# A change to a kernel

A Trainium2 kernel in raw Bass. Each change is traced through the code before it is run; then its result is given, and at the end why.

## The inputs

From the reference program:

~~~python
D_MODEL = 1024
BATCH = 1
SEQ = 256
DEPTH = 2
GRID_W = 64
CTX_LEN = 256
N_EVEN = (DEPTH + 1) // 2
N_ODD = DEPTH // 2
HEAD_DIM = 64
ATTN_HEADS = 8
KV_HEADS = 2
GQA_GROUP = ATTN_HEADS // KV_HEADS
WINDOW = 128
ATTN_BLOCK = 128
ROPE_BASE = 10000.0
GMLP_GROUPS = 8
GMLP_DIM = 64
CHUNK = 128
Q_W = ATTN_HEADS * HEAD_DIM
KV_W = KV_HEADS * HEAD_DIM
A_W = GMLP_GROUPS * GMLP_DIM
IN_W = Q_W + 2 * KV_W + 2 * A_W
MIX_W = Q_W + A_W
POOL_WINDOWS = (2, 4, 8, 16)
POOL_GROUPS = 4
POOL_DIM = D_MODEL // POOL_GROUPS
PEER_HEADS = 8
PEER_NKEYS = 128
PEER_EXPERTS = PEER_NKEYS * PEER_NKEYS
PEER_TOPK = 16
PEER_DKEY = 256
PEER_DHALF = PEER_DKEY // 2
PEER_BLOCK = 128
N_MOD = 6
EPS = 1e-6
N_HEADS = D_MODEL // HEAD_DIM
SB_HEADS = N_HEADS // 4
DIL_HEADS = N_HEADS - SB_HEADS
DIL_PATTERNS = ((128, 1), (512, 4), (2048, 16))
DIL_GROUP_HEADS = DIL_HEADS // len(DIL_PATTERNS)
OUT_WIDTH = (SB_HEADS + DIL_GROUP_HEADS) * HEAD_DIM
BLOCK = 128
N_BUCKETS = 32
D_FF = 2816
def setup_inputs(seed=0):
    out = dict(first_inputs(seed))
    for name, value in second_inputs(seed + 1).items():
        if name != "x":
            out[name + "_2"] = value
    return out
def setup_inputs(seed=0):
    import zlib
    import numpy as np
    out = dict(_drawn_inputs(seed))
    spreads = {}
    factors = {'norm1_g': 3.052,
     'attn_sink': 64.0,
     'gmlp_b_s': 4.895,
     'pool_scale': 5.198,
     'attn_q_norm_2': 8.0,
     'attn_k_norm_2': 8.0,
     'rw_w1_2': 8.0,
     'rw_w2_2': 8.0,
     'rw_a0_2': 2.88,
     'rw_a1_2': 3.211,
     'rw_a2_2': 3.201,
     'rw_kk_2': 28.752,
     'rw_lnx_b_2': 23.297,
     'rw_lnx_g_2': 2.943}
    for name, (base, spread) in spreads.items():
        noise = np.random.default_rng([zlib.crc32(name.encode()), seed]).standard_normal(out[name].shape)
        drawn = base * np.exp(spread * noise) if base else spread * noise
        out[name] = __import__('jax').numpy.asarray(drawn.astype(out[name].dtype))
    for name, factor in factors.items():
        out[name] = (out[name] * factor).astype(out[name].dtype)
    return out
~~~

## The kernel

This version passes the check below. Parts that the changes do not touch are left out, as marked.

~~~python
import contextlib
import numpy as np
import concourse.bass as bass
from concourse import mybir
F32 = mybir.dt.float32
U32 = mybir.dt.uint32
F32R = mybir.dt.float32r
ALU = mybir.AluOpType
ACT = mybir.ActivationFunctionType
AX = mybir.AxisListType.X
P = 128
SEQ = 256
NT = SEQ // P
D = 1024
KD = D // P
# ... lines 16 to 18 left out
HD = 64
# ... lines 20 to 23 left out
GROUPS = 8
# ... lines 25 to 30 left out
BLK = 256
# ... lines 32 to 36 left out
TRIANGLE = 3 * P
RH = 16
C = 32
CH = P // C
SLOTS = 6
# ... lines 42 to 57 left out
    inv = np.power(np.float32(10000.0), -np.arange(quarter, dtype=np.float32) / np.float32(quarter))
# ... lines 59 to 85 left out
    half = N_BUCKETS // 2
# ... lines 87 to 103 left out
        self.sem, self.n = nc.alloc_semaphore(name), 0
    def up(self, ins, by=1):
        ins.then_inc(self.sem, by)
        self.n += by
        return self.n
class Kit:
    def __init__(self, nc, dram):
        self.nc, self.dram, self.counts, self.taken = nc, dram, {}, 0
        self.bank = [nc.alloc_psum_tensor(f"bank{i}", [P, 512], F32) for i in range(8)]
        self.step = {e: Count(nc, f"{e}_step") for e in ("dve", "act", "pool")}
# ... lines 114 to 120 left out
    def dve(self, ins):
        self.nc.vector.wait_ge(self.step["dve"].sem, self.step["dve"].up(ins))
    def pool(self, ins):
        self.nc.gpsimd.wait_ge(self.step["pool"].sem, self.step["pool"].up(ins))
    def act(self, ins):
        self.nc.scalar.wait_ge(self.step["act"].sem, self.step["act"].up(ins))
    def roots(self, act, jobs):
        ready, made = self.count("variance_ready"), self.count("root_made")
        for i, (dst, src) in enumerate(jobs):
            act.wait_ge(ready.sem, made.n + 1)
            made.up(self.nc.scalar.activation(dst, src, ACT.Sqrt))
    def keep_clock(self, bank, times, cols=slice(0, 512)):
        for _ in range(times):
            self.nc.tensor.matmul(bank[:, cols], self.busy[:, 0:P], self.busy[:, cols], start=True, stop=True)
    def load(self, eng, dst, src, slow=False):
        self.count("loaded").up(eng.dma_start(dst, src, allow_slow_non_contiguous=slow), 16)
class Weights:
    def __init__(self, kit):
        nc = kit.nc
        self.ring = nc.alloc_sbuf_tensor("weight_ring", [P, SLOTS, 2048], F32)
# ... lines 141 to 167 left out
        self.kit, self.dram = kit, dram
# ... lines 169 to 179 left out
        self.at = {"multiply": 0, "add": 0, "fetch": 0, "accumulate": 0, "half": HALF_SLOTS}
# ... lines 181 to 302 left out
def opening(kit, dram, rows, bias, xc, hcT, x_hi, x_lo, junk, sc, gains, first_halves):
# ... lines 304 to 307 left out
    copied, made = kit.count("first_part_copied"), kit.count("first_columns_sb_lowered")
# ... lines 309 to 316 left out
    with kit.sb("ss", [P, 3, 2 * NT]) as ss, kit.sb("first_rows", [P, 2, BLK]) as part, \
# ... lines 318 to 393 left out
        def _(dve):
# ... lines 395 to 422 left out
            dve.wait_ge(made.sem, 2)
# ... lines 424 to 446 left out
def first_block(kit, dram, rows, vec, bias, shared):
# ... lines 448 to 454 left out
    with contextlib.ExitStack() as stack:
# ... lines 456 to 469 left out
        heads = late[:, 0:NT * nqk * HD].rearrange("p (t n) -> p t n", t=NT)
# ... lines 471 to 485 left out
        bank = lambda b: kit.bank[b % 2][:, :].rearrange("p (t n) -> p t n", t=2)
# ... lines 487 to 491 left out
        with nc.Block() as block:
# ... lines 493 to 749 left out
            def _(dve):
# ... lines 751 to 831 left out
                def add_gated(j):
                    dve.wait_ge(W.multiplied, b0 + nb + j + 1)
                    cols = slice(j * BLK, (j + 1) * BLK)
# ... lines 835 to 919 left out
def experts(kit, dram, rows, vec, late_bias, shared):
# ... lines 921 to 938 left out
        for hh in range(first, PH):
# ... lines 940 to 976 left out
    with kit.sb("rows", [P, ROW_SLOTS, 2 * D]) as ring, kit.sb("keysT", [P, 2, P]) as keysT, \
# ... lines 978 to 994 left out
        wide = kit.hT[:].rearrange("p k n -> p (k n)")
# ... lines 996 to 1096 left out
        def _(pe):
# ... lines 1098 to 1127 left out
            def spread_row(n):
# ... lines 1129 to 1137 left out
                rowed.up(nc.tensor.matmul(kit.bank[3][:, :], kit.ones[here, 0:P], stage[here, :], start=True, stop=True,
                                          tile_position=(32 * (part + n % 2), 0)))
# ... lines 1140 to 1153 left out
            def pool(T):
                pe.wait_ge(normed.sem, n0 + (3 if T else 5))
                W.wait(pe, b_bands)
                parts = ((mixed, 1), (edge_normed, 0)) if T else ((h[:, 0], 0), (mixed, 1))
                for k in range(KD):
                    for i, (a, s) in enumerate(parts):
                        mm = nc.tensor.matmul(kit.bank[k // 4][:, k % 4 * P:(k % 4 + 1) * P], a[:, k * P:(k + 1) * P],
                                              bands[:, k // 2, s, T * P:(T + 1) * P], start=(i == 0), stop=(i == 1))
                    if k % 4 == 3:
                        pooled.up(mm)
# ... lines 1164 to 1268 left out
        def _(act):
# ... lines 1270 to 1325 left out
            for j, (L, hh, T, k, kind) in enumerate(slots):
# ... lines 1327 to 1443 left out
                if j in NEXT_HIGH_AT:
# ... lines 1445 to 1447 left out
                    nc.scalar.copy((w_high, x_high)[i], W.ring[:, (b_next + i) % SLOTS, :]).then_inc(high_made.sem, 1)
# ... lines 1449 to 1453 left out
        def _(dve):
            step = kit.step["dve"]
# ... lines 1456 to 1463 left out
            def route(g):
# ... lines 1465 to 1468 left out
                for T in tiles:
                    dve.wait_ge(copied.sem, c0 + q + 1)
                    top16s(kit, dve, [(top[:, T, s], itop[:, T, s], sc[:, T, s], spare[:, T, s], 0) for s in range(2)])
                    dve.wait_ge(step.sem, step.n)
# ... lines 1473 to 1475 left out
                for T in tiles:
                    made = step.up(nc.vector.tensor_tensor(
# ... lines 1478 to 1480 left out
                    dve.wait_ge(step.sem, step.n)
# ... lines 1482 to 1516 left out
            def finish(T, last, factor):
                dve.wait_ge(summed.sem, su0 + last + 1)
                for half, bank in enumerate(sums(last)):
                    cols = slice(half * 512, (half + 1) * 512)
                    made = nc.vector.tensor_tensor(out[:, cols], bank[:, :], factor[:, cols], ALU.mult)
# ... lines 1522 to 1530 left out
            def mix(T):
# ... lines 1532 to 1535 left out
                for i in range(2):
                    cols = slice(i * 512, (i + 1) * 512)
                    made = nc.vector.tensor_tensor(out[:, cols], kit.bank[2 + i][:, :], pool_scale[:, cols], ALU.mult)
# ... lines 1539 to 1555 left out
            for j, (L, hh, T, k, kind) in enumerate(slots):
# ... lines 1557 to 1629 left out
                if c == 6:
                    inverse(0, 5)
                    made = modulate(h[:, 0], 0, gain1, shift1)
# ... lines 1633 to 1697 left out
def top16s(kit, dve, jobs):
    nc = kit.nc
    step = kit.step["dve"]
    last = [n for _, _, _, _, n in jobs]
    for stage in range(5):
        for j, (values, indices, data, spare, _) in enumerate(jobs):
            if last[j]:
                dve.wait_ge(step.sem, last[j])
# ... lines 1706 to 1728 left out
        self.squares, self.root, self.factor, self.half = (factors[:, i] for i in range(4))
        self.wide, self.spread = wide, spread
    def block(self, kit, g):
        return kit.weights.ring[:, g % SLOTS, :], self.high[g % SPLIT_SLOTS], self.low[g % SPLIT_SLOTS]
class Turn:
    def __init__(self, kit, halves, gain, banks, pieces, behind=True):
        self.kit, self.halves, self.gain, self.banks, self.pieces, self.behind = kit, halves, gain, banks, pieces, behind
# ... lines 1736 to 1751 left out
        for T, k in self.pieces[i]:
# ... lines 1753 to 1766 left out
    def square(self, act, T, junk):
        if self.behind:
            act.wait_ge(self.added.sem, self.a0 + max(i for i, piece in enumerate(self.pieces) if any(t == T for t, _ in piece)) + 1)
        self.kit.act(self.kit.nc.scalar.activation(junk, self.kit.x[:, T], ACT.Square, accum_out=self.halves.squares[:, T:T + 1]))
    def root(self, act):
        self.kit.nc.scalar.activation(self.halves.root, self.halves.squares, ACT.Sqrt, scale=1.0 / D, bias=self.kit.eps) \
# ... lines 1773 to 1775 left out
        ins = self.kit.nc.vector.reciprocal(self.halves.factor, self.halves.root)
# ... lines 1777 to 1784 left out
class SplitBlocks:
    def __init__(self, kit, halves, nb):
        self.kit, self.halves, self.nb, self.b0 = kit, halves, nb, kit.weights.used
# ... lines 1788 to 1796 left out
    def make_high(self, act, b, reg=None):
# ... lines 1798 to 1801 left out
        self.kit.nc.scalar.copy(hi, w).then_inc(self.high_made.sem, 1)
# ... lines 1803 to 1806 left out
class FeedForward(SplitBlocks):
# ... lines 1808 to 1813 left out
        self.scaled, self.silued, self.ready, self.steps, self.placed, self.spread, self.done = (
            kit.count(n) for n in ("cat_written_gate_scaled", "silued", "cat_low_hidden_ready", "projected_hidden_steps", "factor_placed", "factor_spread",
                                   "mod_sum_added_quarter_summed"))
# ... lines 1817 to 1845 left out
    def up_products(self, pe, f, reg=None, late=None):
        nc, W, halves = self.kit.nc, self.kit.weights, self.halves
        for v in range(2):
            b = self.up_block(f, v)
            self.wait(pe, self.split.sem, self.p0 + b + 1, reg, 6)
            if f > 1 or f == 1 and not self.apart:
                self.wait(pe, self.steps.sem, self.m0 + 4 * (f - 1) + v + 1, reg, 8)
            elif f == 1 and self.spread_bank in (2 * v, 2 * v + 1):
                pe.wait_ge(self.steps.sem, self.m0 + 1)
            w_hi, w_lo = self.shaped(b, KD)
            order = [(s, k) for k in range(KD) for s in range(2)] if f == 0 else [(s, k) for s in range(2) for k in range(KD)]
            for s, k in order:
# ... lines 1858 to 1862 left out
                cols = slice(s * P, (s + 1) * P)
# ... lines 1864 to 1867 left out
    def down_product(self, pe, f, T, half, last=False):
# ... lines 1869 to 1878 left out
        for T in range(NT):
# ... lines 1880 to 1883 left out
        kit, nc = self.kit, self.kit.nc
        self.up_products(pe, 0, late=late)
        pe.wait_ge(self.placed.sem, self.pl0 + 1)
        for T in range(NT):
# ... lines 1888 to 1933 left out
        kit, nc, halves = self.kit, self.kit.nc, self.halves
        dve.wait_ge(self.turn.factored.sem, self.turn.f0 + 1)
        nc.vector.tensor_scalar(halves.half, halves.factor, 0.5, None, ALU.mult)
        for T in range(NT):
            ins = nc.vector.tensor_scalar(halves.spread[:, T, :], kit.ident, halves.factor[:, T:T + 1], None, ALU.mult)
        ins.then_inc(self.placed.sem, 1)
    def scale_gate(self, dve, f, reg=None):
# ... lines 1941 to 1947 left out
        self.wait(dve, self.steps.sem, self.m0 + 4 * f + 1, reg, 8)
        nc.vector.tensor_tensor(gate, gate, self.halves.wide.unsqueeze(1).to_broadcast([P, 2, SEQ]), ALU.mult) \
            .then_inc(self.scaled.sem, 1)
    def lift_low(self, act, f, v, reg=None):
        self.wait(act, self.kit.weights.multiplied, self.b0 + self.up_block(f, v) + 1, reg, 6)
        if v == 1 and f > 0:
            self.wait(act, self.steps.sem, self.m0 + 4 * (f - 1) + 3, reg, 8)
# ... lines 1955 to 1958 left out
    def join(self, dve, f, v, out, reg):
# ... lines 1960 to 1963 left out
        ins.then_inc(self.steps.sem, 1)
    def make_hidden(self, dve, f, reg=None):
# ... lines 1966 to 1969 left out
        self.wait(dve, self.steps.sem, self.m0 + 4 * f + 2, reg, 8)
        self.wait(dve, self.silued.sem, self.s0 + f + 1, reg, 2)
        nc.vector.tensor_tensor(self.gate[:, f % 2], self.gate[:, f % 2], self.lift[:], ALU.mult).then_inc(self.steps.sem, 1)
        self.wait(dve, self.steps.sem, self.m0 + 4 * f + 3, reg, 8)
        nc.vector.tensor_copy(flat(self.hid), self.gate[:, f % 2]).then_inc(self.steps.sem, 1)
        self.wait(dve, self.steps.sem, self.m0 + 4 * f + 4, reg, 8)
# ... lines 1976 to 1995 left out
        T, half = q % 2, q // 2
# ... lines 1997 to 2001 left out
        return self.kit.nc.vector.scalar_tensor_tensor(out=xs, in0=self.kit.bank[4 + 2 * T + half][:, :],
                                                       scalar=self.halves.half[:, T:T + 1], in1=xs, op0=ALU.mult, op1=ALU.add)
def halves_of(kit, stack, shared=()):
# ... lines 2005 to 2029 left out
        for T, k in [(T, k) for k in range(KD) for T in range(NT)] if b == 0 else [(T, k) for T in range(NT) for k in range(KD)]:
# ... lines 2031 to 2042 left out
        for T in range(NT):
# ... lines 2044 to 2048 left out
        for T in range(NT):
# ... lines 2050 to 2053 left out
class Attention:
# ... lines 2055 to 2060 left out
        self.kit, self.halves, self.project = kit, halves, project
# ... lines 2062 to 2065 left out
        self.steps, self.mask = sb("steps", [P, 3, P], F32R), sb("mask", [P, TRIANGLE], F32R)
        self.sq = sb("sq", [P, 8, HD])
        self.st, self.gmax, self.rows = sb("st", [P, 3, 8]), sb("gmax", [P, 8, DIL_GROUPS]), sb("rows", [P, 4, 8])
# ... lines 2069 to 2088 left out
        self.at = {}
# ... lines 2090 to 2098 left out
    def side(self, j):
        return slice(j % 2 * HD, (j % 2 + 1) * HD)
# ... lines 2101 to 2106 left out
    def issue(self, sp):
        kit = self.kit
        kit.load(sp, self.gains[:, 0:2], kit.dram["head_gains"])
        scratch = kit.dram["bias_scratch"]
# ... lines 2111 to 2139 left out
        for hh in range(SB_HEADS):
# ... lines 2141 to 2149 left out
        bank = self.kit.bank[hh % 2]
        after, ones, ident = (self.steps[:, i] for i in range(3))
# ... lines 2152 to 2165 left out
        bank = self.kit.bank[self.SCORE_BANKS[n % 4]]
# ... lines 2167 to 2170 left out
    def mix(self, pe, n):
# ... lines 2172 to 2175 left out
        for kt in range(NT):
            v_high, v_low = (v[:, kt, g, j // 2 * P:(j // 2 + 1) * P] for v in (self.v_high, self.v_low))
            queries, cols = slice(kt * P, SEQ), slice(kt * SEQ, (kt + 2) * P if kt == 0 else TRIANGLE)
# ... lines 2179 to 2182 left out
    def stick_mix(self, pe):
        for hh in range(SB_HEADS):
            pe.wait_ge(self.exped.sem, self.at["exped"] + 8 + hh + 1)
            out = self.kit.bank[1][self.side(hh), hh // 2 * SEQ:(hh // 2 + 1) * SEQ]
            for kt in range(NT):
                cols = slice(0, SEQ) if kt == 0 else slice(SEQ, TRIANGLE)
# ... lines 2189 to 2212 left out
        for hh in range(SB_HEADS):
# ... lines 2214 to 2216 left out
        for hh in range(SB_HEADS):
# ... lines 2218 to 2220 left out
        for hh in range(SB_HEADS):
# ... lines 2222 to 2233 left out
        for hh in range(SB_HEADS):
# ... lines 2235 to 2247 left out
    def prepare(self, dve, l0):
        nc, kit = self.kit.nc, self.kit
# ... lines 2250 to 2253 left out
        nc.vector.tensor_tensor(self.gains[:, 2:3], self.gains[:, 0:1], self.gains[:, 1:2], ALU.mult).then_inc(self.made.sem, 1)
    def squares(self, dve, i):
        nc, kit = self.kit.nc, self.kit
# ... lines 2257 to 2262 left out
        nc, kit = self.kit.nc, self.kit
# ... lines 2264 to 2282 left out
        nc, kit = self.kit.nc, self.kit
# ... lines 2284 to 2292 left out
        self.kit.nc.vector.scalar_tensor_tensor(out=lg, in0=z, scalar=0.0, in1=lg, op0=ALU.max, op1=ALU.add).then_inc(self.softened.sem, 1)
# ... lines 2294 to 2313 left out
def second_block_start(kit, dram, shared):
# ... lines 2315 to 2320 left out
    made = kit.count("columns_ready")
    m0 = made.n
    made.n += 1
    with contextlib.ExitStack() as stack:
# ... lines 2325 to 2342 left out
        with nc.Block() as block:
# ... lines 2344 to 2401 left out
            def _(act):
# ... lines 2403 to 2417 left out
                act.wait_ge(made.sem, m0 + 1)
# ... lines 2419 to 2432 left out
                for i in range(project.nb):
# ... lines 2434 to 2441 left out
                    if 1 <= i <= 8:
                        if i == 1:
                            act.wait_ge(attention.made.sem, attention.at["made"] + 1)
# ... lines 2445 to 2474 left out
            def _(dve):
# ... lines 2476 to 2491 left out
                nc.vector.tensor_tensor(gain[:], kit.gains[:, 0], kit.gains[:, 6], ALU.mult).then_inc(made.sem, 1)
                dve.wait_ge(made.sem, m0 + 1)
# ... lines 2494 to 2572 left out
    with sb("R", [P, NT, D]) as R:
        with sb("K", [P, NT, D]) as K, sb("V", [P, NT, D]) as V, sb("A", [P, NT, D]) as A, \
                sb("KK", [P, NT, D]) as KK, sb("G", [P, NT, D]) as G, sb("bonus", [P, NT, RH]) as bonus, \
# ... lines 2576 to 2583 left out
def project_mixes(kit, dram, R, K, V, A, KK, L, G, rs):
# ... lines 2585 to 2601 left out
    made, squared, ready, rooted = (kit.count(n) for n in ("keys_raw", "keys_squared", "variance_ready", "root_made"))
    m0 = rooted.n
    with kit.sb("mix_high", [P, 2, KD, SEQ], F32R) as x_hi, kit.sb("mix_low", [P, 2, KD, SEQ], F32R) as x_lo, \
# ... lines 2605 to 2645 left out
        def _(act):
# ... lines 2647 to 2667 left out
            for b in range(1, nb + slots):
# ... lines 2669 to 2681 left out
                if b == nb - 1:
                    for T in range(NT):
                        act.wait_ge(made.sem, T + 1)
# ... lines 2685 to 2745 left out
def heads(a):
    return a.rearrange("p (h d) -> p h d", d=HD)
def wide(row, n=HD):
    return row.unsqueeze(2).to_broadcast([P, row.shape[1], n])
def wkv(kit, dram, R, K, V, A, KK, L, G, wide_in, rows, chunks, Kd, turned1, twa, tgb, st, bonus, PC):
    nc, W = kit.nc, kit.weights
    CT, NS, HALF = NT * CH, NT * RH, 8 * HD
    rate = float(np.exp(-0.5))
    chunk = lambda c: slice(c * C, (c + 1) * C)
    other = lambda c: chunk(c + 1 - c % 2 * 2)
    pair = lambda c: slice(c // 2 * 2 * C, c // 2 * 2 * C + 2 * C)
    side = lambda hh: slice(hh % 2 * HD, (hh % 2 + 1) * HD)
    cols = lambda hh: slice(hh * HD, (hh + 1) * HD)
    by_tile = lambda a: a.rearrange("p (t n) -> p t n", t=NT)
    slot = lambda i: W.ring[:, (i + SLOTS // 2) % SLOTS, :]
    up, down, before, rest = (by_tile(slot(i)) for i in (3, 1, 2, 0))
    Ad, XE, XO, WU, KN = up, up, L, rest, rest
    own = lambda c: XE if c % 2 == 0 else XO
# ... lines 2764 to 2768 left out
    ln, g2, g2b, tg = turned1[:].rearrange("p a k n -> p a (k n)"), Kd[:, 0], Kd[:, 1], twa
    xw, xa = (a[:].rearrange("p t (a n) -> p (t a) n", n=SEQ) for a in (A, L))
    scratch = by_tile(slot(4))
    KV = W.ring[:, SLOTS // 2 + 1:SLOTS // 2 + 3, :].rearrange("p s (c n) -> p (s c) n", c=4)
    XT, terms = (slot(4)[:, i * C * C:(i + 1) * C * C].rearrange("p (j t) -> p j t", j=C) for i in range(2))
    sy = slot(5)[:, 0:C * C].rearrange("p (j t) -> p j t", j=C)
    inv = slot(5)[:, C * C:2 * C * C].rearrange("p (u t) -> p u t", t=C)
# ... lines 2776 to 2789 left out
    k_state, a_state, bonus_read = (kit.count(n) for n in ("k_state", "a_state", "bonus_products"))
    within, within_out, kv, kv_out = (kit.count(n) for n in ("within_made", "within_copied", "kv_made", "kv_copied"))
    made, made_act, made_dve = kit.count("w_made"), kit.count("w_copied_act"), kit.count("w_copied_dve")
    read, filled, written, grown, shown = (kit.count(n) for n in ("state_read", "u_filled", "state_products", "state_grown", "state_shown"))
    shared, drained, first_done = kit.count("u_shared"), kit.count("shares_drained"), kit.count("first_tile_done")
    with kit.sb("arT", [P, NT, 2 * KD, 5, C]) as arT, \
# ... lines 2796 to 2817 left out
                count.up(eng((KT if name == "k" else BT)[T][:, k:k + 4], plain(bank)))
        def wait_placed(eng, j, half):
            if (j, half) in on_act:
                eng.wait_ge(placed.sem, on_act.index((j, half)) + 1)
            else:
# ... lines 2823 to 2829 stand in the diff
        quarter = lambda a, q: a[:, q // 2, q % 2 * 512:(q % 2 + 1) * 512]
        steps = [(n, n // CH, n % CH) for n in range(CT)]
        @block.sync
        def _(sp):
            for i, row in enumerate((dram["rw_ka_2"], dram["rw_rk_2"].rearrange("e h d -> e (h d)"))):
                rows_in.up(sp.dma_start(rows[:, i], bcast(row, D)), 16)
            rows_in.up(sp.dma_start(chunks[:], dram["chunks"]), 16)
            for T in range(NT):
                sp.wait_ge(within_out.sem, 4 * (T + 1))
                sp.wait_ge(masked_k.sem, 2 * NT)
                for c in range(CH):
                    own_in.up(sp.dma_start(GV[chunk(c), T], own(c)[other(c), T]), 16)
            for i, name in enumerate(("rw_lnx_g_2", "rw_lnx_b_2")):
                late_in.up(sp.dma_start(ln[:, i], bcast(dram[name], D)), 16)
            sp.wait_ge(bonus_read.sem, NT)
            late_in.up(sp.dma_start(g2, dram["rw_g2_2"][0, 0:P]), 16)
# ... lines 2846 to 2852 stand in the diff
        def _(pe):
            pe.wait_ge(low_in.sem, 32)
            for k in range(KD):
                mw = nc.tensor.matmul(kit.bank[0][0:64, 0:SEQ], w1in[:, k], xw[:, k], start=(k == 0), stop=(k == KD - 1))
                ma = nc.tensor.matmul(kit.bank[1][64:P, 0:SEQ], a1in[:, k], xa[:, k], start=(k == 0), stop=(k == KD - 1))
# ... lines 2858 to 2860 left out
            for T in range(NT):
                tokens = slice(T * P, (T + 1) * P)
# ... lines 2863 to 2879 left out
            def flip(j):
                name, T = jobs[j]
                src, sem = {"r": (R, r_scaled), "a": (Ad, a_scaled), "kk": (KK, kk_scaled), "k": (Kd, k_scaled)}[name]
# ... lines 2883 to 2935 left out
            for T in range(NT):
                pe.wait_ge(k_state.sem, T + 1)
                pe.wait_ge(within_out.sem, 4 * (T + 1))
                for hh in range(RH):
                    for c in range(CH):
                        mm = nc.tensor.matmul(kit.bank[own_banks[T][c]][side(hh), hh // 2 * HD:(hh // 2 + 1) * HD], K[chunk(c), T, cols(hh)],
                                              V[chunk(c), T, cols(hh)], start=True, stop=True, tile_position=(c * C, hh % 2 * HD))
                kv.up(mm)
            def w2(T, b, halves=(0, 1)):
                for half in halves:
                    for hh in range(8 * half, 8 * half + 8):
                        for c in range(CH):
                            mm = nc.tensor.matmul(kit.bank[b + half][chunk(c), hh % 8 * HD:(hh % 8 + 1) * HD],
# ... lines 2949 to 2961 stand in the diff
                        pe.wait_ge((made_act, made_dve)[g].sem, 1)
                    else:
                        pe.wait_ge(filled.sem, 4 * (T * CH + c - 1) + 2 * g + 2)
                    for hh in range(8 * g, 8 * g + 8):
                        mm = nc.tensor.matmul(kit.bank[4 + g][side(hh), hh % 8 // 2 * HD:(hh % 8 // 2 + 1) * HD], A[chunk(c), T, cols(hh)],
                                              WU[chunk(c), T, cols(hh)], start=True, stop=True, tile_position=(c * C, hh % 2 * HD))
# ... lines 2968 to 3027 stand in the diff
            for half in range(2):
                share(1, half, (CH - 1,))
            pe.wait_ge(innered.sem, 6)
            pe.wait_ge(late_in.sem, 16 * 7)
            pe.wait_ge(shown.sem, 4 * (CT - 1))
            for i in range(2):
                half = slice(i * 512, (i + 1) * 512)
                for T in range(NT):
                    nc.tensor.matmul(kit.bank[2 * T + i][:, :], tg[:, T * P:(T + 1) * P], g2[:, half], start=True, stop=False)
                for j in range(4):
                    to = slice(j % 2 * 64, j % 2 * 64 + 64)
# ... lines 3039 to 3042 left out
        def _(act):
# ... lines 3044 to 3079 left out
                exps(rest, T, 2 + 2 * T, -1.0, 5 + 2 * T)
            act.wait_ge(summed.sem, 9)
            exped.up(nc.scalar.activation(PC[:].rearrange("p k t c -> p (k t c)"), kit.bank[2][:, 0:KD * CT], ACT.Exp, scale=-rate))
            for T in range(NT):
                for half in range(2):
                    act.wait_ge(within.sem, 2 * T + half + 1)
# ... lines 3086 to 3092 stand in the diff
            def evacuate(n, dst, src):
# ... lines 3094 to 3101 stand in the diff
                    act.wait_ge(grown.sem, 2 * n - 1 + g)
# ... lines 3103 to 3121 stand in the diff
                act.wait_ge(centred.sem, c0 + T + 1)
                squared.up(nc.scalar.activation(K[:, T], R[:, T], ACT.Square))
                act.wait_ge(ready.sem, m0 + T + 1)
                rooted.up(nc.scalar.activation(st[:, T, 3], st[:, T, 2], ACT.Sqrt))
        @block.vector
        def _(dve):
            step, add, mul = kit.dve, ALU.add, ALU.mult
            tt, stt = nc.vector.tensor_tensor, nc.vector.scalar_tensor_tensor
# ... lines 3130 to 3186 left out
            for i in range(C - 1):
                n, later = C - 1 - i, XT[:, 0:i + 1, i + 1:]
                step(tt(terms[:, 0:i + 1, 0:n], XT[:, 0:i + 1, i].unsqueeze(2).to_broadcast([P, i + 1, n]),
                        sy[:, i, i + 1:].unsqueeze(1).to_broadcast([P, i + 1, n]), mul))
                ins = tt(later, later, terms[:, 0:i + 1, 0:n], add)
                step(ins)
                if i in (4, 10):
                    mask(GK, P, 2 * NT, masked_k, i // 10, 0 if i == 10 else 6)
                if i == 14:
                    for T in range(NT):
                        dve.wait_ge(exped.sem, 12 + 2 * T)
                        k_state.up(tt(K[:, T], K[:, T], rest[:, T], mul))
# ... lines 3199 to 3205 stand in the diff
            def grow(n):
                for g in range(2):
                    if n:
                        dve.wait_ge(carried.sem, 2 * (n - 1) + g + 1)
# ... lines 3210 to 3242 stand in the diff
                centred.up(tt(heads(R[:, T]), heads(R[:, T]), wide(st[:, T, 0]), ALU.subtract))
            def variance(T):
                dve.wait_ge(squared.sem, c0 + T + 1)
                step(nc.vector.tensor_reduce(st[:, T, 1], heads(K[:, T]), AX, add))
                ready.up(nc.vector.tensor_scalar(st[:, T, 2], st[:, T, 1], 1.0 / HD, GN_EPS, mul, add))
            def normalise(T):
                dve.wait_ge(rooted.sem, m0 + T + 1)
                step(nc.vector.reciprocal(st[:, T, 3], st[:, T, 3]))
                step(tt(heads(R[:, T]), heads(R[:, T]), wide(st[:, T, 3]), mul))
                step(tt(R[:, T], R[:, T], ln[:, 0], mul))
                step(tt(R[:, T], R[:, T], V[:, T], add))
            def apply_gate(T):
                for i in range(2):
# ... lines 3256 to 3262 stand in the diff
            for i in range(2):
                h = slice(i * HALF, (i + 1) * HALF)
                dve.wait_ge(shared.sem, 5 + i)
                ins = tt(R[:, 1, h], Y[:, 1, h], kit.bank[6 + i][:, :], add)
            step(ins)
# ... lines 3268 to 3274 left out
        def _(pool):
            cleared.up(nc.gpsimd.memset(XT, 0.0))
            pool.wait_ge(cleared.sem, 1)
            cleared.up(nc.gpsimd.memset(slot(4)[:, 0:C * C:C + 1], 1.0))
            pool.wait_ge(within_out.sem, 4 * NT)
            cleared.up(nc.gpsimd.memset(Y[chunk(0), 0, :], 0.0))
            gtt = nc.gpsimd.tensor_tensor
            pool.wait_ge(kv_out.sem, CT)
            for n in range(1, CT - 1):
                for g in range(2):
# ... lines 3285 to 3302 stand in the diff
    t0, i0, o0 = turned.n, high.n, low.n
    jobs = [(T, k) for T in range(NT) for k in (0, 4)]
    turned.n += len(jobs)
    high.n += len(jobs)
    low.n += len(jobs)
    with contextlib.ExitStack() as stack:
# ... lines 3309 to 3319 left out
        with nc.Block() as block:
            @block.sync
            def _(sp):
# ... lines 3323 to 3325 left out
                for q, piece in enumerate(QUARTERS):
                    T, half = piece[0][0], q // 2
                    cols = slice(half * 512, (half + 1) * 512)
# ... lines 3329 to 3354 left out
            def _(act):
                blocks.make_high(act, 0)
                for j, (T, k) in enumerate(jobs):
                    act.wait_ge(turned.sem, t0 + j + 1)
                    nc.scalar.copy(place(r_hi, T, k), source(j)).then_inc(high.sem, 1)
# ... lines 3360 to 3395 left out
    W.add([blocks[i] for i in IN_ORDER])
# ... lines 3397 to 3405 left out
    W.add([blocks[i] for i in ATTENTION_ORDER])
# ... lines 3407 to 3414 left out
def build(nc, dram, out):
    kit = Kit(nc, dram)
    kit.x = nc.alloc_sbuf_tensor("x_res", [P, NT, D], F32)
    kit.h = nc.alloc_sbuf_tensor("h", [P, NT, D], F32)
    kit.hT = nc.alloc_sbuf_tensor("hT", [P, KD, SEQ], F32)
    kit.ones = nc.alloc_sbuf_tensor("ones", [P, P], F32)
    kit.eps = nc.alloc_sbuf_tensor("eps", [P, 1], F32)[:]
    kit.gains = nc.alloc_sbuf_tensor("gain_columns", [P, 7, KD], F32)
    kit.consts = nc.alloc_sbuf_tensor("const_table", [P, sum(n for _, n in CONST_PARTS)], F32)
    at = {}
    o = 0
    for name, n in CONST_PARTS:
        at[name] = kit.consts[:, o:o + n]
        o += n
    kit.pick = at["pick"]
    kit.ident, kit.after, kit.lt, kit.le, kit.ends, kit.iota16 = (at[n] for n in ("ident", "after", "lt", "le", "ends", "iota16"))
    kit.strict = at["strict"]
    kit.window = at["window"].rearrange("p (t n) -> p t n", t=NT)
    kit.cos = at["cos"].rearrange("p (t n) -> p t n", t=NT)
    kit.sin = at["sin"].rearrange("p (t n) -> p t n", t=NT)
    kit.busy = kit.consts[:, P + 8:P + 8 + 2 * P].bitcast(mybir.dt.bfloat16)
    kit.weights = Weights(kit)
    plan_weights(kit.weights, dram)
    rows = ModRows(kit, dram)
    with kit.sb("halves_a", [P, 2, 2048], F32R) as halves_a, kit.sb("halves_b", [P, 2, 2048], F32R) as halves_b:
        shared = (halves_a, halves_b)
# ... lines 3441 to 3460 left out
def kernel(**inputs):
# ... lines 3462 to 3480 left out
    rows = _np.concatenate([inputs["peer_down"], inputs["peer_up"]], axis=-1).reshape(-1, 2 * D)
# ... lines 3482 to 3504 left out
    heads = _np.stack([_np.tile(inputs[n].reshape(-1), 2) for n in ("attn_q_norm_2", "attn_k_norm_2")], 1)
# ... lines 3506 to 3518 left out
~~~

## The check

Each version is built for the chip and then run in the instruction-level simulator with its race detector on. The run must end, and the outputs must be finite and agree with the reference within bounds. A version can fail by a data race, a semaphore race, a deadlock, NaN or inf, wrong values, a read of memory that it has not written, or a refusal by the build. The simulator fills memory that was never written with NaN and refuses most reads of bytes that still belong to an earlier tile.

## Change 1, to the kernel above

~~~diff
--- before.py
+++ after.py
@@ -2823,7 +2823,8 @@
                 eng.wait_ge(placed_dve.sem, j - 2)
         own_banks = ((2, 3, 4, 5), (0, 1, 6, 7))
         w1_part = lambda T, c: arT[:, T, c // 2::2, c % 2 * 3, :]
-        by_pair = lambda c: kit.bank[c][:, 0:KD * C].rearrange("p (k t) -> p k t", t=C)
+        part_bank = lambda T, c: 6 + c % 2 if T or c >= 2 else 1
+        by_pair = lambda T, c: kit.bank[part_bank(T, c)][:, 0:KD * C].rearrange("p (k t) -> p k t", t=C)
         spread = lambda bank: kit.bank[bank][:, :].rearrange("p (x f t) -> p x f t", f=2, t=C)
         plain = lambda bank: kit.bank[bank][:, :].rearrange("p (n t) -> p n t", n=4)
         in_group = lambda a, g, i: a.rearrange("p (b i d) -> p b i d", i=2, d=HD)[:, 4 * g:4 * g + 4, i]
@@ -2846,7 +2847,7 @@
             for j in range(4):
                 late_in.up(sp.dma_start(g2b[32 * j:32 * j + 32, :], dram["rw_g2_2"][0, P:160]), 16)
             sp.wait_ge(shared.sem, 6)
-            sp.wait_ge(first_done.sem, 1)
+            sp.wait_ge(first_done.sem, 2)
             sp.wait_ge(grown.sem, 2 * (CT - 1))
             W.issue(sp, W.used + SLOTS)
         @block.tensor
@@ -2949,13 +2950,22 @@
                                                   inv[chunk(c), T * RH + hh, :], own(c)[chunk(c), T, cols(hh)], start=True, stop=True,
                                                   tile_position=(c * C, c * C))
                     made.up(mm)
-            def w1(T, chunks_of, b):
-                for hh in range(RH):
-                    for i, c in enumerate(chunks_of):
-                        mm = nc.tensor.matmul(kit.bank[b + i][side(hh), hh // 2 * C:(hh // 2 + 1) * C], KK[chunk(c), T, cols(hh)],
+            def w2_piece(half, piece):
+                for hh in range(8 * half + 4 * piece, 8 * half + 4 * piece + 4):
+                    for c in range(CH):
+                        mm = nc.tensor.matmul(kit.bank[6 + half][chunk(c), hh % 8 * HD:(hh % 8 + 1) * HD],
+                                              inv[chunk(c), RH + hh, :], own(c)[chunk(c), 1, cols(hh)], start=True, stop=True,
+                                              tile_position=(c * C, c * C))
+                if piece == 1:
+                    made.up(mm)
+            def w1(T, chunks_of, heads_of=range(RH)):
+                for hh in heads_of:
+                    for c in chunks_of:
+                        mm = nc.tensor.matmul(by_pair(T, c)[side(hh), hh // 2, :], KK[chunk(c), T, cols(hh)],
                                               inv[chunk(c), T * RH + hh, :], start=True, stop=True,
                                               tile_position=(c * C, hh % 2 * HD))
-                made.up(mm)
+                if heads_of[-1] == RH - 1:
+                    made.up(mm)
             def write(T, c):
                 for g in range(2):
                     if (T, c) == (0, 0):
@@ -2968,60 +2978,80 @@
                     written.up(mm)
             def carry(half):
                 nc.tensor.matmul(kit.bank[6 + half][:, :], kit.ident, GV[:, 1, half * HALF:(half + 1) * HALF], start=True, stop=True)
-            def share(T, half, chunks_of):
-                for hh in range(8 * half, 8 * half + 8):
+            def share(T, half, chunks_of, heads_of=range(8)):
+                for hh in (8 * half + i for i in heads_of):
                     for c in chunks_of:
                         mm = nc.tensor.matmul(kit.bank[6 + half][chunk(c), hh % 8 * HD:(hh % 8 + 1) * HD],
                                               GA[chunk(c), T * RH + hh, C:], WU[chunk(c), T, cols(hh)],
                                               start=(T == 0), stop=True, tile_position=(c * C, c * C), skip_group_check=True)
-                shared.up(mm)
+                if heads_of[-1] == 7:
+                    shared.up(mm)
+            def beside_fill(n):
+                if n == 1:
+                    pe.wait_ge(made_act.sem, 2)
+                    w2_piece(0, 0)
+                if n in (2, CT - 1):
+                    kit.keep_clock(kit.bank[4], 2)
+                if n == 3:
+                    pe.wait_ge(made_dve.sem, 3)
+                    w2_piece(1, 0)
+                if n == 4:
+                    pe.wait_ge(made_dve.sem, 4)
+                    w1(1, (2, 3), range(8))
+                if n == 5:
+                    pe.wait_ge(made_dve.sem, 5)
+                    share(0, 1, range(CH), range(4))
+                if n == 6:
+                    share(0, 0, range(CH), range(4))
+            def beside_growth(n):
+                if n == 1:
+                    w2_piece(0, 1)
+                if n == 2:
+                    pe.wait_ge(made_act.sem, 4)
+                    w1(1, (0, 1))
+                if n == 3:
+                    w2_piece(1, 1)
+                if n == 4:
+                    w1(1, (2, 3), range(8, RH))
+                if n == 5:
+                    share(0, 1, range(CH), range(4, 8))
+                if n == 6:
+                    share(0, 0, range(CH), range(4, 8))
             pe.wait_ge(kv_out.sem, CH)
-            kit.keep_clock(kit.bank[2], 8)
-            pe.wait_ge(kv_out.sem, CT)
+            kit.keep_clock(kit.bank[2], 2)
+            pe.wait_ge(kv_out.sem, CH + 2)
             pe.wait_ge(solved.sem, 1)
             w2(0, 6)
-            w1(0, range(CH), 0)
             pe.wait_ge(a_state.sem, NT)
             write(0, 0)
+            pe.wait_ge(kv_out.sem, CT)
+            w1(0, (1, 2, 3))
             for n, T, c in steps[1:]:
                 if n == 1:
-                    pe.wait_ge(made_act.sem, 3)
-                    pe.wait_ge(made_dve.sem, 3)
+                    pe.wait_ge(made_dve.sem, 2)
+                if n in (2, 3):
+                    pe.wait_ge(made_act.sem, n)
                 if n == CH:
                     pe.wait_ge(made_act.sem, 5)
-                    pe.wait_ge(made_dve.sem, 5)
                 if n == CH + 2:
                     pe.wait_ge(made_act.sem, 6)
-                    pe.wait_ge(made_dve.sem, 6)
                 for g in range(2):
                     if n >= 2:
                         pe.wait_ge(shown.sem, 4 * (n - 2) + 2 * g + 2)
                     if g == 0:
-                        kit.keep_clock(kit.bank[0], 3, slice(256, 512))
+                        kit.keep_clock(kit.bank[0], 2)
                     pe.wait_ge(grown.sem, 2 * n - 1 + g)
                     for hh in range(8 * g, 8 * g + 8):
                         mm = nc.tensor.matmul(kit.bank[2 * g + hh % 2][pair(c), hh % 8 // 2 * HD:(hh % 8 // 2 + 1) * HD],
                                               block_of(T, hh, c), S[side(hh), hh // 2, :], start=True, stop=True)
                     read.up(mm)
-                kit.keep_clock(kit.bank[4], 3, slice(256, 512))
-                if n == 1:
-                    w2(1, 6, (0,))
-                if n in (2, 3):
-                    pe.wait_ge(made_act.sem, n + 2)
-                    pe.wait_ge(made_dve.sem, n + 2)
-                    w1(1, (0, 1) if n == 2 else (2, 3), 6)
-                if n == CH:
-                    pe.wait_ge(made_act.sem, 6)
-                    pe.wait_ge(made_dve.sem, 6)
-                if n in (CH, CH + 1):
-                    share(0, n - CH, range(CH))
+                beside_fill(n)
                 if n < CT - 1:
                     write(T, c)
-                if n == 1:
-                    w2(1, 6, (1,))
-            pe.wait_ge(drained.sem, 2)
+                beside_growth(n)
             pe.wait_ge(own_in.sem, 16 * CT)
-            for half in range(2):
+            for half in (1, 0):
+                pe.wait_ge(drained.sem, 2 - half)
                 carry(half)
                 share(1, half, range(CH - 1))
             pe.wait_ge(filled.sem, 4 * (CT - 1))
@@ -3086,7 +3116,7 @@
                     for i, dst in enumerate((XE, XO)):
                         within_out.up(nc.scalar.copy(dst[:, T, half * HALF:(half + 1) * HALF],
                                                      kit.bank[own_banks[T][2 * i + half]][:, :]))
-            for n, T, c in steps:
+            for n, T, c in steps[:CH] + [steps[CH + c] for c in (2, 3, 0, 1)]:
                 act.wait_ge(kv.sem, T + 1)
                 kv_out.up(nc.scalar.copy(KV[:, n], kit.bank[own_banks[T][c]][:, :]))
             act.wait_ge(a_state.sem, NT)
@@ -3094,8 +3124,8 @@
                 act.wait_ge(made.sem, n)
                 made_act.up(nc.scalar.copy(dst, src))
             evacuate(1, WU[:, 0, 0:HALF], kit.bank[6][:, :])
-            for c in (0, 2):
-                evacuate(3, w1_part(0, c), by_pair(c))
+            for c in (2, 3):
+                evacuate(3, w1_part(0, c), by_pair(0, c))
             act.wait_ge(cleared.sem, 3)
             for n, T, c in steps[1:]:
                 for g in range(2 if n < CT - 1 else 0):
@@ -3103,19 +3133,23 @@
                     for k in range(4 * g, 4 * g + 4):
                         ins = nc.scalar.activation(part[:, k], S[:, k], ACT.Copy, scale=PC[:, k, T, c:c + 1])
                     parted.up(ins)
-                if n == 1:
+                if n == 2:
                     evacuate(4, WU[:, 1, 0:HALF], kit.bank[6][:, :])
-                if n in (2, 3):
-                    evacuate(4 + n, w1_part(1, 2 * n - 4), by_pair(6))
+                if n == 3:
+                    evacuate(5, w1_part(1, 0), by_pair(1, 0))
+                if n == 5:
+                    evacuate(7, w1_part(1, 2), by_pair(1, 2))
+                if n == CT - 1:
+                    act.wait_ge(shared.sem, 2)
+                    drained.up(nc.scalar.copy(KV[:, 0], kit.bank[6][:, :]))
                 for g in range(2):
                     act.wait_ge(read.sem, 2 * (n - 1) + g + 1)
                     for i in range(2):
                         shown.up(nc.scalar.copy(in_group(Y[chunk(c), T], g, i),
                                                 kit.bank[2 * g + i][other(c), 0:4 * HD].rearrange("p (b d) -> p b d", d=HD)))
-                if n in (CH, CH + 1):
-                    i = n - CH
-                    act.wait_ge(shared.sem, i + 1)
-                    drained.up(nc.scalar.copy(KV[:, i], kit.bank[6 + i][:, :]))
+                if n == CH + 1:
+                    act.wait_ge(shared.sem, 1)
+                    drained.up(nc.scalar.copy(KV[:, 1], kit.bank[7][:, :]))
             for a in (tg, tgb):
                 innered.up(nc.scalar.activation(a[:], a[:], ACT.Sigmoid))
             for T in range(NT):
@@ -3199,7 +3233,6 @@
             solved.up(nc.vector.transpose(inv.rearrange("p u t -> p t u"), XT.rearrange("p j t -> p t j")))
             for T in range(NT):
                 a_state.up(tt(A[:, T], A[:, T], rest[:, T], mul))
-            dve.wait_ge(a_state.sem, NT)
             def evacuate(n, dst, src):
                 dve.wait_ge(made.sem, n)
                 made_dve.up(nc.vector.tensor_copy(dst, src))
@@ -3210,33 +3243,34 @@
                     dve.wait_ge(written.sem, 2 * n + g + 1)
                     grown.up(tt(S[:, 4 * g:4 * g + 4], KVp[:, n, 4 * g:4 * g + 4],
                                 kit.bank[4 + g][:, 0:4 * HD].rearrange("p (a v) -> p a v", v=HD), add))
-            for T in range(NT):
-                bonus_read.up(tt(scratch[:, T], R[:, T], Kd[:, T], mul))
-            dve.wait_ge(bonus_read.sem, NT)
-            for T in range(NT):
-                ins = tt(scratch[:, T], scratch[:, T], rows[:, 1], mul)
-            step(ins)
             def weigh(T):
+                dve.wait_ge(bonus_read.sem, T + 1)
+                step(tt(scratch[:, T], scratch[:, T], rows[:, 1], mul))
                 bonus_read.up(nc.vector.tensor_reduce(bonus[:, T], heads(scratch[:, T]), AX, add))
+            dve.wait_ge(a_state.sem, NT)
+            bonus_read.up(tt(scratch[:, 0], R[:, 0], Kd[:, 0], mul))
             evacuate(2, WU[:, 0, HALF:], kit.bank[7][:, :])
-            weigh(0)
-            for c in (1, 3):
-                evacuate(3, w1_part(0, c), by_pair(c))
+            bonus_read.up(tt(scratch[:, 1], R[:, 1], Kd[:, 1], mul))
             dve.wait_ge(kv_out.sem, CT)
             grow(0)
+            evacuate(3, w1_part(0, 1), by_pair(0, 1))
             for n, T, c in steps[1:]:
+                if n == 3:
+                    evacuate(5, w1_part(1, 1), by_pair(1, 1))
+                if n == CH:
+                    evacuate(6, WU[:, 1, HALF:], kit.bank[7][:, :])
+                    dve.wait_ge(made_dve.sem, 4)
+                if n == CH + 1:
+                    evacuate(7, w1_part(1, 3), by_pair(1, 3))
                 for g in range(2):
                     dve.wait_ge(read.sem, 2 * (n - 1) + g + 1)
                     for i in range(2):
                         rows_of = in_group(WU[chunk(c), T], g, i)
                         filled.up(tt(rows_of, kit.bank[2 * g + i][chunk(c), 0:4 * HD].rearrange("p (b d) -> p b d", d=HD), rows_of, add))
-                if n in (2, 3):
-                    evacuate(4 + n, w1_part(1, 2 * n - 3), by_pair(7))
                 if n < CT - 1:
                     grow(n)
-                if n == 1:
-                    weigh(1)
-                    evacuate(5, WU[:, 1, HALF:], kit.bank[7][:, :])
+                if n <= NT:
+                    weigh(n - 1)
             def centre(T):
                 step(nc.vector.tensor_reduce(st[:, T, 0], heads(R[:, T]), AX, add))
                 step(nc.vector.tensor_scalar(st[:, T, 0], st[:, T, 0], 1.0 / HD, None, mul))
@@ -3256,7 +3290,7 @@
                     half = slice(i * 512, (i + 1) * 512)
                     dve.wait_ge(outer.sem, 8 + i + 1)
                     tt(R[:, T, half], R[:, T, half], kit.bank[2 * T + i][:, :], mul)
-            dve.wait_ge(first_done.sem, 1)
+            dve.wait_ge(first_done.sem, 2)
             centre(0)
             variance(0)
             dve.wait_ge(shown.sem, 4 * (CT - 1))
@@ -3285,18 +3319,22 @@
                     a = slice(4 * g, 4 * g + 4)
                     pool.wait_ge(parted.sem, 2 * (n - 1) + g + 1)
                     carried.up(gtt(KVp[:, n, a], KVp[:, n, a], part[:, a], ALU.add))
-                if n <= NT:
-                    pool.wait_ge(bonus_read.sem, NT + n)
-                    kit.pool(gtt(heads(V[:, n - 1]), heads(V[:, n - 1]), wide(bonus[:, n - 1]), ALU.mult))
-                if n in (CH - 1, CH):
+                if n in (2, 3):
+                    pool.wait_ge(bonus_read.sem, n + 1)
+                    kit.pool(gtt(heads(V[:, n - 2]), heads(V[:, n - 2]), wide(bonus[:, n - 2]), ALU.mult))
+                if n == CH:
                     pool.wait_ge(late_in.sem, 16 * 7)
-                    kit.pool(gtt(V[:, n - CH + 1], V[:, n - CH + 1], ln[:, 1], ALU.add))
+                    kit.pool(gtt(V[:, 0], V[:, 0], ln[:, 1], ALU.add))
                 if n == CH + 1:
                     pool.wait_ge(shown.sem, 4 * (CH - 1))
                     pool.wait_ge(own_in.sem, 16 * CT)
                     kit.pool(gtt(R[:, 0], Y[:, 0], GV[:, 0], ALU.add))
+                if n == CH + 2:
+                    pool.wait_ge(drained.sem, 1)
+                    first_done.up(gtt(R[:, 0, HALF:], R[:, 0, HALF:], KV[:, 1], ALU.add))
+                    kit.pool(gtt(V[:, 1], V[:, 1], ln[:, 1], ALU.add))
             pool.wait_ge(drained.sem, 2)
-            first_done.up(gtt(R[:, 0], R[:, 0], KV[:, 0:2].rearrange("p c n -> p (c n)"), ALU.add))
+            first_done.up(gtt(R[:, 0, 0:HALF], R[:, 0, 0:HALF], KV[:, 0], ALU.add))
 def mix_out_to_end(kit, dram, R, out):
     nc, W, x = kit.nc, kit.weights, kit.x
     turned, high, low, stored = (kit.count(n) for n in ("turned", "turned_high", "turned_out_dve", "stored"))
~~~

### Trace

1. Hunks in order.
- `part_bank`/`by_pair(T, c)`: w1 output banks move to 1, 6, 7.
- SP and DVE wait `first_done` 2; Pool raises it twice.
- New `w2_piece`; `w1` and `share` take `heads_of`; `beside_fill`, `beside_growth`; `write(0, 0)` ahead of `w1(0, (1, 2, 3))`; `keep_clock` over all 512 columns of banks 0 and 4; tail order (1, 0) with `drained`.
- ACT: `kv_out` order 0,1,2,3,6,7,4,5; evacuations and drains move.
- DVE: bonus work split, `weigh` gains a wait, evacuations move.
- Pool: V work moves, R[:, 0] added in halves.

2. Numbers: CH=4, CT=8, steps n=1..7. `part_bank`: (0,1)→1, (0,2)→6, (0,3)→7, (1,0)→6, (1,1)→7, (1,2)→6, (1,3)→7. `made`: 1, 2 from `w2(0, 6)`; 3 `w1(0,...)`; 4 growth(1); 5 growth(2); 6 growth(3); 7 growth(4). `w1(1, (2, 3), range(8))` ends at head 7 and raises nothing. `made_act`: 1 WU half; 2 (0,2); 3 (0,3); 4 at n=2; 5 at n=3; 6 at n=5. `made_dve`: 1 bank 7; 2 (0,1); 3 at n=3; 4 at n=4; 5 at n=5. `shared`: 1 at n=5 (half 1, bank 7), 2 at n=6 (half 0, bank 6), 3 to 6 in the tail.

3. Prologue banks. `own_banks[1]` = (0,1,6,7). `kv_out` 5 and 6 are steps 6, 7, banks 6 and 7, so `pe.wait_ge(kv_out.sem, CH + 2)` frees them for `w2(0, 6)`. Banks 4, 5 (`write`) and bank 2 (`keep_clock`) are free at `kv_out` 4. Bank 1 is step 5, the eighth copy, covered by `pe.wait_ge(kv_out.sem, CT)`. Does `w1(0,...)` overwrite banks 6, 7 before evacuation? `write(0, 0)` waits `(made_act, made_dve)[g]` ≥ 1, which closes both. Dropping chunk 0 of tile 0 is harmless to the read matmuls, since `steps[1:]` starts at c=1; `block_of` is left out.

4. Bank 6 in the loop. fill(1) waits `made_act` 2 before `w2_piece(0, 0)`. ACT copies at n=2 on `made` 4; growth(2) waits `made_act` 4. ACT copies (1,0) at n=3 (`made_act` 5); step 4 opens with `made_act` 5 before fill(4). ACT copies (1,2) at n=5 (6); step 6 opens with `made_act` 6 before `share(0, 0, ...)`. The drain waits `shared` 2 and gives `drained` 2, which `carry(0)` awaits. The chain is unbroken.

5. Bank 7. ACT reads (0,3) as `made_act` 3. `w1(1, (0, 1))` at growth(2) writes it after `made_act` 4, which counts that copy. DVE copies (1,1) as `made_dve` 3, awaited by fill(3). `evacuate(6, ...)` gives 4, awaited by fill(4). `evacuate(7, ...)` gives 5, awaited by fill(5). The drain at ACT n=5 waits `shared` 1; `carry(1)` waits `drained` 1. Closed at each hand-over.

6. Are the w1 parts copied before the read matmuls use them? n=1 needs (0,1): `made_dve` 2, which also frees bank 1. n=2, 3: `made_act` 2, 3. n=4 needs (1,0): `made_act` 5. n=5 needs (1,1): `made_dve` 3, waited at fill(3). n=6: `made_act` 6. n=7 needs (1,3): `made_dve` 5, waited at fill(5).

7. WU[:, 1]. The first DVE fill of tile 1 is n=4. Half 0 was written by ACT (`made_act` 4), and PE waited 5 before `read`; half 1 is DVE's own copy, fenced by `dve.wait_ge(made_dve.sem, 4)`. `w2_piece` reads `own(c)[.., 1, ..]` with XO = L and XE = `up`; Y's storage is left out, and the half-1 read moves from n=1 to n=3, while ACT writes Y of tile 0 only until n=4, which follows `read` of step 4. `share(0, ...)` reads WU[:, 0] after `filled` waits in `write(0, 3)` and `write(1, 0)` (12+2).

8. Deadlock? ACT n=2 waits `made` 4, after `write(0, 1)`, needing only `filled` of n=1. DVE n=3 waits `made` 5: growth(2) needs `made_act` 4, which ACT gives after `grown` 3, 4 from grow(1). ACT n=3 then passes. DVE n=4 needs `made` 6: `made_dve` 3 and `write(0, 3)`, both earlier. n=5 needs `made` 7 from step 4. PE step 6 waits `shown` of n=4 only; the ACT drain at n=5 needs growth(5), reachable. ACT n=7 waits `shared` 2 from growth(6), needing `write(1, 2)` on `filled` of n=6. Pool n=6 waits `drained` 1 after `carried` for n=6. No cycle forms.

9. Widened `keep_clock`. Bank 0, all columns, at g=0: ACT's read of bank 0 at n−1 is `shown` 4(n−2)+1, inside the wait 4(n−2)+2. DVE's fill read at n−1 is covered by the `filled` wait in `write` of step n−1. At n=1 ACT's kv read is under `kv_out` 8. The read matmuls then rewrite columns 0:256 with `start=True`. Bank 4 at n=2, 7: it follows `grown` 2n−1, which is grow(n−1) g=0 (grown 2(n−1)+1), the last reader; `write` with `start=True` follows.

10. Split accumulation. Tile 0 shares use `start=True` each, so the split and intervening matmuls in other banks do nothing to them. In the tail `carry(half)` and its shares stay adjacent per bank. The final `share(1, half, (CH - 1,))` order is still 0, 1, so `shared` 5+i still names bank 6+i.

11. KV slots as drain targets. KV[:, 1] is written at ACT n=5, KV[:, 0] at n=7. Their readers as KVp are grow(0), grow(1) and Pool n=1, long ordered through `grown` waits on ACT. Pool n=6 reads KV[:, 1] after `drained` 1 and adds to R[:, 0, HALF:], written at n=5 under `kit.pool`'s own wait. The last add touches 0:HALF after `drained` 2; the columns are disjoint. `first_done` 2 needs both.

12. Bonus. `bonus_read`: 1, 2 products; 3 `weigh(0)` at n=1; 4 `weigh(1)` at n=2. Pool n=2 waits 3, n=3 waits 4. `weigh(T)` waits T+1 for its product. SP's `bonus_read` ≥ NT still means both Kd reads are done before `g2` lands. `scratch` is slot 4, shared with XT; `dve.wait_ge(a_state.sem, NT)` still precedes the first product, and those instructions follow the transpose on DVE's in-order queue as before the move. Pool's write of R[:, 0] follows its `bonus_read` waits.

13. V. V[:, 0]: multiply n=2, add n=4; V[:, 1]: multiply n=3, add n=6, each fenced by `kit.pool`. Does DVE read V[:, 1] too early? The add completes before the last `first_done.up`, and DVE waits `first_done` 2. Semaphore ambiguity: `drained`, `made_act`, `first_done` each have one producing engine; `shared` and `made` come from matmuls, which the Trainium skill (TensorE: Matmul & The Clock Gate) says complete in program order.

14. Row tiles into one bank. `w1` puts each chunk in its own bank. Across matmul groups, `keep_clock` into bank 0 sits after `write` into banks 4, 5; fill(4) and growth(4) keep chunk 2 in bank 6, chunk 3 in bank 7. The skill (PSUM — Partial Sum Buffer) forbids different row tiles in one bank × quadrant at once; `w2_piece` and `share` give each chunk its own quadrant, and in the step loop the changes of writer in banks 6 and 7 are separated by evacuation waits.

15. Weighing. Every bank hand-over, count and moved read closes on a printed wait. The riskiest new access is the full-width `keep_clock(kit.bank[0], 2)` over columns that ACT and DVE read, closed by `pe.wait_ge(shown.sem, 4 * (n - 2) + 2 * g + 2)` and the `filled` wait in `write`. The forecast is a pass.

Verdict before the run: it passes the check (chance of passing: 77 in 100).

### Result

The version passed the check. It also gave the right result on a Trainium2 chip.

## Why change 1 passed

A near version failed with a data race:

~~~text
PsumBankConflict: PSUM bank conflict (core 0): PE WRITE(bank2) and the earlier Activation READ(bank2) both use PSUM bank 2, partitions 0-31, and nothing orders them: the earlier instruction is Activation instruction #2273 and engine PE is only synchronized with Activation instructions through #2272.
Prior Instruction I-20602 : ACT TensorCopy wait:S[w_made]>=4 out=[dt.float32@arT_80_set+160:[[5120, 128], [320, 8], [1, 32]]] in=[dt.float32@bank2_set+256:[[512, 128], [1, 256]]]  update:S[w_copied_act]++1
[cut]
~~~

From that version to this one (the hunks that bear on the fault; 6 others are left out):

~~~diff
--- before.py
+++ after.py
@@ -2824,6 +2824,6 @@
         own_banks = ((2, 3, 4, 5), (0, 1, 6, 7))
         w1_part = lambda T, c: arT[:, T, c // 2::2, c % 2 * 3, :]
-        upper = lambda T, c: KD * C if T or c >= 2 else 0
-        by_pair = lambda T, c: kit.bank[c][:, upper(T, c):upper(T, c) + KD * C].rearrange("p (k t) -> p k t", t=C)
+        part_bank = lambda T, c: 6 + c % 2 if T or c >= 2 else 1
+        by_pair = lambda T, c: kit.bank[part_bank(T, c)][:, 0:KD * C].rearrange("p (k t) -> p k t", t=C)
         spread = lambda bank: kit.bank[bank][:, :].rearrange("p (x f t) -> p x f t", f=2, t=C)
         plain = lambda bank: kit.bank[bank][:, :].rearrange("p (n t) -> p n t", n=4)
@@ -2962,6 +2962,5 @@
                 for hh in heads_of:
                     for c in chunks_of:
-                        at = upper(T, c) + hh // 2 * C
-                        mm = nc.tensor.matmul(kit.bank[c][side(hh), at:at + C], KK[chunk(c), T, cols(hh)],
+                        mm = nc.tensor.matmul(by_pair(T, c)[side(hh), hh // 2, :], KK[chunk(c), T, cols(hh)],
                                               inv[chunk(c), T * RH + hh, :], start=True, stop=True,
                                               tile_position=(c * C, hh % 2 * HD))
@@ -2990,27 +2989,33 @@
             def beside_fill(n):
                 if n == 1:
+                    pe.wait_ge(made_act.sem, 2)
                     w2_piece(0, 0)
+                if n in (2, CT - 1):
+                    kit.keep_clock(kit.bank[4], 2)
+                if n == 3:
+                    pe.wait_ge(made_dve.sem, 3)
+                    w2_piece(1, 0)
+                if n == 4:
+                    pe.wait_ge(made_dve.sem, 4)
+                    w1(1, (2, 3), range(8))
+                if n == 5:
+                    pe.wait_ge(made_dve.sem, 5)
+                    share(0, 1, range(CH), range(4))
+                if n == 6:
+                    share(0, 0, range(CH), range(4))
+            def beside_growth(n):
+                if n == 1:
+                    w2_piece(0, 1)
                 if n == 2:
-                    w1(1, (0, 1), range(8))
+                    pe.wait_ge(made_act.sem, 4)
+                    w1(1, (0, 1))
                 if n == 3:
-                    w2_piece(1, 0)
                     w2_piece(1, 1)
                 if n == 4:
                     w1(1, (2, 3), range(8, RH))
                 if n == 5:
+                    share(0, 1, range(CH), range(4, 8))
+                if n == 6:
                     share(0, 0, range(CH), range(4, 8))
-                if n == 6:
-                    share(0, 1, range(CH), range(4, 8))
-            def beside_growth(n):
-                if n == 1:
-                    w2_piece(0, 1)
-                if n == 2:
-                    w1(1, (0, 1), range(8, RH))
-                if n == 3:
-                    w1(1, (2, 3), range(8))
-                if n == 4:
-                    share(0, 0, range(CH), range(4))
-                if n == 5:
-                    share(0, 1, range(CH), range(4))
             pe.wait_ge(kv_out.sem, CH)
             kit.keep_clock(kit.bank[2], 2)
@@ -3021,25 +3026,19 @@
             write(0, 0)
             pe.wait_ge(kv_out.sem, CT)
-            w1(0, (1,))
-            w1(0, (2, 3))
+            w1(0, (1, 2, 3))
             for n, T, c in steps[1:]:
                 if n == 1:
                     pe.wait_ge(made_dve.sem, 2)
-                if n == 2:
-                    pe.wait_ge(made_act.sem, 2)
-                if n == 3:
-                    pe.wait_ge(made_dve.sem, 3)
+                if n in (2, 3):
+                    pe.wait_ge(made_act.sem, n)
                 if n == CH:
-                    pe.wait_ge(made_act.sem, 4)
-                    pe.wait_ge(made_dve.sem, 5)
+                    pe.wait_ge(made_act.sem, 5)
                 if n == CH + 2:
-                    pe.wait_ge(made_act.sem, 5)
-                if n == CH + 3:
-                    pe.wait_ge(made_dve.sem, 6)
+                    pe.wait_ge(made_act.sem, 6)
                 for g in range(2):
                     if n >= 2:
                         pe.wait_ge(shown.sem, 4 * (n - 2) + 2 * g + 2)
                     if g == 0:
-                        kit.keep_clock(kit.bank[4], 3, slice(256, 512))
+                        kit.keep_clock(kit.bank[0], 2)
                     pe.wait_ge(grown.sem, 2 * n - 1 + g)
                     for hh in range(8 * g, 8 * g + 8):
@@ -3126,5 +3125,6 @@
                 made_act.up(nc.scalar.copy(dst, src))
             evacuate(1, WU[:, 0, 0:HALF], kit.bank[6][:, :])
-            evacuate(4, w1_part(0, 2), by_pair(0, 2))
+            for c in (2, 3):
+                evacuate(3, w1_part(0, c), by_pair(0, c))
             act.wait_ge(cleared.sem, 3)
             for n, T, c in steps[1:]:
~~~

The risk lies in the PSUM banks that hold the `w1` products while the step loop runs. The state-read matmuls write `kit.bank[2 * g + hh % 2]`, banks 0 to 3, at every step. The near version kept the `w1` parts in those banks, `kit.bank[c]` from column `upper(T, c)`, which is 256 for every part but (0,1). ACT's `evacuate(4, w1_part(0, 2), by_pair(0, 2))` read bank 2 from column 256, matching the message (`S[w_made]>=4`, `bank2_set+256`). PE waited for that copy only at `n == 2`, and the only printed PE write to bank 2 between `w1(0, (2, 3))` and that wait is the g=1 read matmul at n=1, which writes columns 0:256.

Disjoint columns give no protection. The Trainium skill, "PSUM — Partial Sum Buffer", states that two engines on one bank × quadrant collide whichever columns they touch, and the message applies the same rule.

`part_bank = lambda T, c: 6 + c % 2 if T or c >= 2 else 1` keeps all parts but (0,1) out of banks 0 to 3. Part (0,1) in bank 1 is closed by `pe.wait_ge(made_dve.sem, 2)` at n=1. Banks 6 and 7 now change owner often; each new writer follows an evacuation wait, such as `pe.wait_ge(made_act.sem, 2)` before `w2_piece(0, 0)` and `made_act` 4 before `w1(1, (0, 1))`.

The trace in hindsight. The forecast was right. Steps 3 to 6 decided it, above all step 6's "`made_dve` 2, which also frees bank 1". Step 8 miscounts: PE step 6 waits `shown` 18 and 20, which ACT raises at n=5, not n=4; no cycle follows, because ACT makes those copies before its drain at n=5. Step 9 says that `write` follows `keep_clock` on bank 4, which holds at n=2 but not at n=7, where `if n < CT - 1` skips `write`. Step 15 ranked `keep_clock(kit.bank[0], 2)` riskiest, whereas the near version broke on the bank of the `w1` parts. Step 3 rested on the left-out `block_of`, step 7 on Y's left-out storage, steps 11 and 12 on the left-out definition of `KVp` and on DVE queue order. The pass under the race detector and the right result on a chip settle these for this input.

To carry over. When matmul results are parked in PSUM while a loop keeps writing PSUM, list the banks the loop writes at each trip and check that PE waits for the evacuation before its next write to the same bank × quadrant; different columns of that bank do not separate the two engines.
